# Recurrent and convolution mixing layer with gated feed-forward, embedding gate, norms

A Trainium2 kernel in raw Bass for eight cores, and a series of changes to it. Each change is traced through the code, then its result is given.

The kernel builds a list of operations per engine; `P.op` records readers and writers on `Res` objects and turns them into semaphore waits, and `P.alias` hands the recorded accesses of one resource to another that shares its bytes. `run_tasks` walks a task list, and `wget` keeps four weight slots of `wsl` loading on the pool queue ahead of the matmuls that use them. The phases are an input norm, an mLSTM and short convolution into `yT`, an output projection into `xres`, a feed-forward in three groups through `aT`, and a gated embedding term added in `pg_task`. `pg_task` handles 512 columns at a time and defers the update of `xres` and `acc` by one step through the list `late` and `ple_rest`. `final_rs` and `final_ops` then normalise each half of `xres` and store it from the sync queue.

## The inputs

The reference program's inputs, by name, type and shape, before any split over the cores:

~~~text
x: float32 [4, 2048, 2048]
p: float32 [1, 4, 2048, 256]
norm_mix_g: float32 [1, 2048]
w_in: float32 [1, 2048, 6152]
b_igate: float32 [1, 4]
b_fgate: float32 [1, 4]
short_conv_w: float32 [1, 3, 1024]
mh_norm_g: float32 [1, 1024]
w_out: float32 [1, 2048, 2048]
norm_ffn_g: float32 [1, 2048]
w_up: float32 [1, 2048, 11264]
ffn_conv_w: float32 [1, 3, 11264]
ffn_conv_b: float32 [1, 11264]
w_down: float32 [1, 5632, 2048]
norm_ple_g: float32 [1, 2048]
w_ple_gate: float32 [1, 2048, 2048]
w_ple_proj: float32 [1, 256, 2048]
final_norm_g: float32 [2048]
~~~

## The kernel

This version passes the check below. Parts that the changes do not touch are left out, as marked.

~~~python
import contextlib
import numpy as np
import concourse.bass as bass
import concourse.mybir as mybir
from concourse.bass_utils import run_bass_kernel_spmd
F32 = mybir.dt.float32
BF16 = mybir.dt.bfloat16
AF = mybir.ActivationFunctionType
ALU = mybir.AluOpType
EPS = 1e-6
NS = 4
N_DMA_SEMS = 8
C_G1, C_G2, C_G3, C_GF = 0, 16, 32, 48
C_SCW = 64
C_FCW = 88
C_FCB = 352
C_BIF = 440
C_GMH = 448
C_TRI = 1472
C_ONE = 1600
C_IDN = 1728
NCST = 1856
class Res:
    __slots__ = ("name", "writer", "readers", "rdma")
    def __init__(self, name):
        self.name = name
        self.writer = None
        self.readers = {}
        self.rdma = []
class Op:
    __slots__ = ("eng", "fn", "deps", "signal", "sem", "val", "is_dma")
    def __init__(self, eng, fn, is_dma):
        self.eng = eng
        self.fn = fn
        self.deps = []
        self.signal = False
        self.sem = None
        self.val = 0
        self.is_dma = is_dma
ENGS = ("pe", "act", "dve", "pool", "sp")
class Prog:
    def __init__(self, nc):
        self.nc = nc
        self.ops = {e: [] for e in ENGS}
    def op(self, eng, fn, reads=(), writes=(), dma=False):
        o = Op(eng, fn, dma)
        deps = []
        for r in reads:
            if r.writer is not None:
                deps.append(r.writer)
        for w in writes:
            if w.writer is not None:
                deps.append(w.writer)
            deps.extend(w.readers.values())
            deps.extend(w.rdma)
        seen = set()
        for d in deps:
            if id(d) in seen or d is o:
                continue
            seen.add(id(d))
            if d.eng == "pe" and eng == "pe" and not d.is_dma:
                continue
            d.signal = True
            o.deps.append(d)
        for r in reads:
            if dma:
                r.rdma.append(o)
            else:
                r.readers[eng] = o
        for w in writes:
            w.writer = o
            w.readers = {}
            w.rdma = []
        self.ops[eng].append(o)
        return o
    def alias(self, new, olds):
        for r in olds:
            for d in ([r.writer] if r.writer is not None else []) + list(r.readers.values()) + r.rdma:
                new.rdma.append(d)
    def emit(self):
        nc = self.nc
        with contextlib.ExitStack() as st:
            esem = {e: st.enter_context(nc.semaphore("s_" + e)) for e in ENGS}
            dsem = {e: [st.enter_context(nc.semaphore("d_%s%d" % (e, i))) for i in range(N_DMA_SEMS)]
                    for e in ("sp", "act", "pool")}
            for e in ENGS:
                cnt = 0
# ... lines 88 to 125 left out
            def _(eng):
                run("pe", eng)
            @block.scalar
            def _(eng):
                run("act", eng)
            @block.vector
            def _(eng):
                run("dve", eng)
            @block.gpsimd
            def _(eng):
                run("pool", eng)
            @block.sync
            def _(eng):
                run("sp", eng)
def build_nc(debug=()):
    nc = bass.Bass("TRN2", target_bir_lowering=False)
    dt_in = lambda n, s: nc.dram_tensor(n, s, F32, kind="ExternalInput").ap()
# ... lines 143 to 153 left out
    outT = nc.dram_tensor("outT", [2048, 1024], F32, kind="ExternalOutput").ap()
    dbg_out = {}
    for name, shape in debug:
        dbg_out[name] = nc.dram_tensor("dbg_" + name, list(shape), F32, kind="ExternalOutput").ap()
    kview = lambda w: w.rearrange("(k p) n -> p k n", p=128)
    w_ppv, pTv, outTv = map(kview, (w_pp, pT, outT))
    blk = lambda wb, cb, kc=16: wb[cb].rearrange("p (k n) -> p k n", k=kc)
    slab_off = {}
# ... lines 162 to 167 left out
    P = Prog(nc)
    sb = nc.alloc_sbuf_tensor
    cst = sb("cst_sb", [128, NCST], F32)
    cbf = sb("cbf", [128, 256], BF16)
    ones_bf = cbf[:, 0:128]
    ident_bf = cbf[:, 128:256]
    wsl = sb("wsl", [128, NS, 4096], BF16)
    hT = sb("hT", [128, 16, 1152], BF16)
    arena = sb("arena", [128, 16416], F32)
    yTt = sb("yT", [128, 16416], BF16)
    NE = 7296
    regE = sb("regE", [128, NE], F32)
    psA = nc.alloc_psum_tensor("psA", [128, 3, 512], F32)
    psB = nc.alloc_psum_tensor("psB", [128, 3, 512], F32)
    psC = nc.alloc_psum_tensor("psC", [128, 512], F32)
    psD = nc.alloc_psum_tensor("psD", [128, 1024], BF16)
# ... lines 184 to 189 left out
    banksB = [(psB[:, i, :], RpsB[i]) for i in range(3)]
    pools = {"tm": banksA + banksB, "fm": [(psA, RpsA), (psB, RpsB)], "tmi": 0, "fmi": 0}
    def set_pools(tm, fm):
        pools["tm"] = tm
        pools["fm"] = fm
    Rcst = Res("cst")
    Rcbf = Res("cbf")
    RhT = [Res("hT%d" % k) for k in range(16)]
    ar_bf = arena[:, :].bitcast(BF16)
    slab = [arena[:, 0:4096].rearrange("p (k n) -> p k n", k=16),
            arena[:, 4096:8192].rearrange("p (k n) -> p k n", k=16)]
    Rslab = [Res("slab0"), Res("slab1")]
    slab_p = [arena[:, 2048 * i:2048 * (i + 1)].rearrange("p (k n) -> p k n", k=16) for i in range(4)]
    Rslab_p = [Res("slabp%d" % i) for i in range(4)]
    k_tm = ar_bf[:, 0:4608].rearrange("p (t n) -> p t n", t=9)
    vw = ar_bf[:, 4608:13824].rearrange("p (t h n) -> p t h n", t=9, h=4)
    kT = ar_bf[:, 13824:18432].rearrange("p (h n) -> p h n", h=4)
    qT = ar_bf[:, 18432:23040].rearrange("p (h n) -> p h n", h=4)
    og = ar_bf[:, 23040:32256].rearrange("p (t n) -> p t n", t=9)
    k_tm_p = ar_bf[:, 18432:22016].rearrange("p (t n) -> p t n", t=7)
    vw_p = ar_bf[:, 22016:29184].rearrange("p (t h n) -> p t h n", t=7, h=4)
    RqT = [Res("qT%d" % h) for h in range(4)]
    RkT = [Res("kT%d" % h) for h in range(4)]
    Rk_tm = [Res("k_tm%d" % t) for t in range(9)]
    Rvw = [Res("vw%d" % t) for t in range(9)]
    Rog = [Res("og%d" % t) for t in range(9)]
    Rk_tm_p = [Res("k_tm_p%d" % t) for t in range(7)]
    Rvw_p = [Res("vw_p%d" % t) for t in range(7)]
    resAB = Rk_tm + Rvw + RkT
    resC = RqT + Rog
    resCp = Rk_tm_p + Rvw_p
    xres = arena[:, 0:16416].rearrange("p (k n) -> p k n", k=16)
    Rxres = [Res("xres%d" % k) for k in range(16)]
    yT = yTt[:, :].rearrange("p (k n) -> p k n", k=16)
    RyT = [Res("yT%d" % k) for k in range(16)]
    hTp = yTt[:, 0:16 * 896].rearrange("p (k n) -> p k n", k=16)
    RhTp = [Res("hTp%d" % k) for k in range(16)]
    aT = yTt[:, 0:16 * 1024].rearrange("p (k n) -> p k n", k=16)
    RaT = [Res("aT%d" % k) for k in range(16)]
    ppw = yTt[:, 12288:16384].rearrange("p (k n) -> p k n", k=2)
    Rppw = Res("ppw")
    pTb = sb("pTb", [128, 2048], BF16)[:, :].rearrange("p (k n) -> p k n", k=2)
    RpTb = Res("pTb")
    e_bf = regE[:, :].bitcast(BF16)
    E32 = regE[:, 0:1024].rearrange("p (h n) -> p h n", h=4)
    Cbf = e_bf[:, 2048:3072].rearrange("p (h n) -> p h n", h=4)
    Sm = e_bf[:, 3072:3584].rearrange("p (h n) -> p h n", h=4)
    ym = e_bf[:, 3584:4608]
    junk = regE[:, 2304:2560]
    so = [2560]
    def small(n):
        v = regE[:, so[0]:so[0] + n]
        so[0] += n
        return v
    class GateSet:
        def __init__(self, T, tag):
            self.T = T
            r3 = lambda v: v.rearrange("p (t n) -> p t n", t=T)
            self.gates = r3(small(8 * T))
            self.etmp = r3(small(4 * T))
            self.nlf = r3(small(4 * T))
            self.arg = r3(small(4 * T))
            self.wp = r3(small(4 * T))
            self.ebt = r3(small(4 * T))
            self.ebs = r3(small(4 * T))
            o = so[0]
            self.wpb = e_bf[:, 2 * o:2 * o + 4 * T].rearrange("p (t n) -> p t n", t=T)
            so[0] += 2 * T
            mk = lambda n: Res(n + tag)
            self.Rgates, self.Retmp, self.Rnlf, self.Rarg = mk("gates"), mk("etmp"), mk("nlf"), mk("arg")
            self.Rwp, self.Rwpb, self.Rebt, self.Rebs = mk("wp"), mk("wpb"), mk("ebt"), mk("ebs")
        def all_res(self):
            return [self.Rgates, self.Retmp, self.Rnlf, self.Rarg, self.Rwp, self.Rwpb, self.Rebt, self.Rebs]
    Gp = GateSet(7, "_p")
    Gx = GateSet(9, "_x")
    En = small(4)
    d1 = small(4); d2 = small(4); d3 = small(4); rec = small(4); cc = small(4)
    ss = small(4); t1 = small(4); t2 = small(4); lnr = small(4); rr = small(4); rowsc = small(4)
    nbf = e_bf[:, 2 * so[0]:2 * so[0] + 4]; so[0] += 2
    rs_col = small(8)
    Rrs_col = Res("rs_col")
    rs = small(512)
    assert so[0] <= 4100
    RE32 = [Res("E32_%d" % h) for h in range(4)]
# ... lines 274 to 276 left out
    Rsm = {n: Res(n) for n in "d1 d2 d3 rec cc ss t1 t2 lnr rr rowsc".split()}
    Rrs = Res("rs")
    mlstm_small_res = RE32 + RCbf + [RSm, Rym, Rjunk, REn, Rnbf, Rrs] + list(Rsm.values()) + Gp.all_res() + Gx.all_res()
    gcs = [regE[:, 4100:5129], regE[:, 5129:6158]]
# ... lines 281 to 289 left out
    Rupu = [Res("upu0"), Res("upu1")]
    rs2 = regE[:, 4140:5166]
    acc = regE[:, 5166:6192]
    tmpq = regE[:, 6192:7218]
    unr = [acc, tmpq]
    Rrs2 = Res("rs2"); Racc = Res("acc"); Rtmpq = Res("tmpq")
    Runr = [Res("unr0"), Res("unr1")]
    sgt = [regE[:, 0:512], regE[:, 512:1024]]
    ppt = [regE[:, 1024:1536], regE[:, 1536:2048]]
    Rsgt = [Res("sgt0"), Res("sgt1")]
    Rppt = [Res("ppt0"), Res("ppt1")]
    cs = lambda off, n=1: cst[:, off:off + n]
    triM = cst[:, C_TRI:C_TRI + 128]
    onesF = cst[:, C_ONE:C_ONE + 128]
# ... lines 304 to 306 left out
    def wget(i):
        while wstate["issued"] < min(i + NS, len(wq)):
            j = wstate["issued"]
            src, kc, ncol = wq[j]
            dst = wsl[:, j % NS, 0:kc * ncol].rearrange("p (k n) -> p k n", k=kc)
            o = P.op("pool", lambda e, dst=dst, src=src: e.dma_start(out=dst, in_=src),
                     writes=[Rslot[j % NS]], dma=True)
            if j < NS and wstate.get("gate") is not None:
                g = wstate["gate"]
                g.signal = True
                o.deps.append(g)
            wstate["issued"] += 1
# ... lines 319 to 321 left out
    def task(src, kc, ncol, fn):
        tasks.append(("w", (src, kc, ncol), fn))
    def call(fn):
        tasks.append(("c", None, fn))
    def run_tasks():
        for t in tasks:
            if t[0] == "w":
                wq.append(t[1])
        n = 0
        for t in tasks:
            if t[0] == "w":
                slot, rs_ = wget(n)
                n += 1
                t[2](slot, rs_)
            else:
                t[2]()
    def tap(name, ap, reads):
        if name in dbg_out:
            P.op("pool", lambda e: e.dma_start(out=dbg_out[name], in_=ap), reads=reads, writes=[Res("dbg")], dma=True)
    def rstd_from_psum(ps_ap, out_rs, Rps, Rout, div):
        P.op("act", lambda e: e.activation(out=out_rs, in_=ps_ap, func=AF.Ln, bias=EPS, scale=1.0 / div),
             reads=[Rps], writes=[Rout])
        P.op("act", lambda e: e.activation(out=out_rs, in_=out_rs, func=AF.Exp, scale=-0.5),
             reads=[Rout], writes=[Rout])
    def norm_slab(c0, s, n, goff, dst, Rdst, W=256):
        w = min(W, n - s * W)
        if W == 256:
            sl = slab[s % 2][:, :, 0:w]
            Rs = Rslab[s % 2]
        else:
            sl = slab_p[s % 4][:, :, 0:w]
            Rs = Rslab_p[s % 4]
        so_, _w = slab_off[(c0, s)]
        assert _w == w
        o = P.op("sp", lambda e: e.dma_start(out=sl, in_=xsl[:, so_:so_ + 16 * w].rearrange("p (k n) -> p k n", k=16)),
                 writes=[Rs], dma=True)
        if c0 == 0 and s == 3:
            wstate["gate"] = o
        sq = sqd[:, :, 0:w]
        P.op("act", lambda e: e.activation(out=sq, in_=sl, func=AF.Square), reads=[Rs], writes=[Rsqd])
        for k in range(16):
            P.op("pe", lambda e, k=k: e.matmul(psC[:, 0:w], lhsT=ones_bf, rhs=sqd[:, k, 0:w], start=(k == 0), stop=(k == 15)),
                 reads=[Rsqd, Rcbf], writes=[RpsC])
        rstd_from_psum(psC[:, 0:w], rs[:, 0:w], RpsC, Rrs, 2048.0)
        for k in range(16):
            if True:
                P.op("dve", lambda e, k=k: e.scalar_tensor_tensor(
                    out=dst[:, k, s * W:s * W + w], in0=sl[:, k, :], scalar=cs(goff + k), in1=rs[:, 0:w],
                    op0=ALU.mult, op1=ALU.mult), reads=[Rs, Rrs, Rcst], writes=[Rdst[k]])
            else:
                Rk = Res("slabk")
                P.op("pool", lambda e, k=k: e.tensor_scalar(out=sl[:, k, :], in0=sl[:, k, :], scalar1=cs(goff + k), scalar2=None, op0=ALU.mult),
                     reads=[Rs, Rcst], writes=[Rk])
                P.op("pool", lambda e, k=k: e.tensor_tensor(out=dst[:, k, s * 256:s * 256 + w], in0=sl[:, k, :], in1=rs[:, 0:w], op=ALU.mult),
                     reads=[Rs, Rk, Rrs], writes=[Rdst[k]])
    def prefix_slab(s):
# ... lines 378 to 380 left out
        o = P.op("sp", lambda e: e.dma_start(out=sl, in_=xsl[:, so_:so_ + 16 * 128].rearrange("p (k n) -> p k n", k=16)),
                 writes=[Rs], dma=True)
        if s == 3:
            wstate["gate"] = o
# ... lines 385 to 388 left out
        P.op("dve", lambda e: e.tensor_tensor(out=hTp[:, :, 128 * s:128 * (s + 1)], in0=sl,
                                              in1=cst[:, C_G1:C_G1 + 16].unsqueeze(2).broadcast_to([128, 16, 128]), op=ALU.mult),
             reads=[Rs, Rcst], writes=RhTp)
    def prefix_rs():
        P.op("act", lambda e: e.activation(out=rs_col[:, 0:7], in_=psC[:, 64:71], func=AF.Ln, bias=EPS, scale=1.0 / 2048.0),
             reads=[RpsC], writes=[Rrs_col])
        P.op("act", lambda e: e.activation(out=rs_col[:, 0:7], in_=rs_col[:, 0:7], func=AF.Exp, scale=-0.5),
             reads=[Rrs_col], writes=[Rrs_col])
    def sumsq_hook(f, col0, w, first):
        if first:
            P.op("act", lambda e: e.activation(out=acc[:, 0:w], in_=xres[:, f, col0:col0 + w], func=AF.Square),
                 reads=[Rxres[f]], writes=[Racc])
        else:
            P.op("act", lambda e: e.activation(out=tmpq[:, 0:w], in_=xres[:, f, col0:col0 + w], func=AF.Square),
                 reads=[Rxres[f]], writes=[Rtmpq])
            P.op("dve", lambda e: e.tensor_tensor(out=acc[:, 0:w], in0=acc[:, 0:w], in1=tmpq[:, 0:w], op=ALU.add),
                 reads=[Racc, Rtmpq], writes=[Racc])
    def next_bank():
        tm = pools["tm"]
        b = tm[pools["tmi"] % len(tm)]
        pools["tmi"] += 1
        return b
    def next_group():
        fm = pools["fm"]
        g = fm[pools["fmi"] % len(fm)]
        pools["fmi"] += 1
        return g
    def tok_major_proj(slot, Rs, src, Rsrc, tile_list, ncol, evac):
        for t in tile_list:
            ps, Rp = next_bank()
            for k in range(16):
                P.op("pe", lambda e, k=k, t=t, ps=ps: e.matmul(ps[:, 0:ncol], lhsT=src[:, k, t * 128:(t + 1) * 128],
                                                                rhs=slot[:, k, 0:ncol], start=(k == 0), stop=(k == 15)),
                     reads=[Rsrc[k], Rs], writes=[Rp])
            evac(t, ps[:, 0:ncol], Rp)
# ... lines 424 to 437 left out
    def gate_math(G):
        T = G.T
# ... lines 440 to 458 left out
    def if_task(G, src, Rsrc, rsc=None):
        T = G.T
# ... lines 461 to 478 left out
    def v_task(G, src, Rsrc, vwb, Rvwb, h, rsc=None):
        def consume(slot, Rs):
            def evac(t, ps, Rp):
                if rsc is None:
                    P.op("dve", lambda e: e.tensor_scalar(out=vwb[:, t, h, :], in0=ps, scalar1=G.wp[:, t, h:h + 1], scalar2=None,
                                                          op0=ALU.mult), reads=[Rp, G.Rwp], writes=[Rvwb[t]])
                else:
                    P.op("dve", lambda e: e.tensor_scalar(out=vwb[:, t, h, :], in0=ps, scalar1=rsc[:, t:t + 1], scalar2=G.wp[:, t, h:h + 1],
                                                          op0=ALU.mult, op1=ALU.mult), reads=[Rp, G.Rwp, Rrs_col], writes=[Rvwb[t]])
            tok_major_proj(slot, Rs, src, Rsrc, range(G.T), 256, evac)
        task(blk(w_in_b, 16 + h), 16, 256, consume)
# ... lines 490 to 492 left out
            def evac(t, ps, Rp):
                if rsc is None:
                    P.op("act", lambda e: e.activation(out=kb[:, t, 256 * j:256 * (j + 1)], in_=ps, func=AF.Copy),
                         reads=[Rp], writes=[Rkb[t]])
                else:
                    P.op("act", lambda e: e.activation(out=kb[:, t, 256 * j:256 * (j + 1)], in_=ps, func=AF.Identity, scale=rsc[:, t:t + 1]),
                         reads=[Rp, Rrs_col], writes=[Rkb[t]])
# ... lines 500 to 511 left out
    def q_task(j):
        def consume(slot, Rs):
            for jj in range(2):
                h = 2 * j + jj
                ps, Rb = feat_major_proj(slot, Rs, jj, hT, RhT, 16, qk_slices)
                P.op("act", lambda e, ps=ps, h=h: e.activation(out=qT[:, h, :].rearrange("p (s n) -> p s n", s=3),
                                                                in_=ps[:, :, 0:384], func=AF.Identity, scale=float(128 ** -0.5)),
                     reads=Rb, writes=[RqT[h]])
        task(blk(w_in_b, 12 + j), 16, 256, consume)
    def o_task(j):
        def consume(slot, Rs):
            def evac(t, ps, Rp):
                P.op("act", lambda e: e.activation(out=junk[:, 0:256], in_=ps, func=AF.Sigmoid), reads=[Rp], writes=[Rjunk])
                P.op("dve", lambda e: e.tensor_tensor(out=og[:, t, 256 * j:256 * (j + 1)], in0=junk[:, 0:256],
                                                      in1=cst[:, C_GMH + 256 * j:C_GMH + 256 * (j + 1)], op=ALU.mult),
                     reads=[Rjunk, Rcst], writes=[Rog[t]])
            tok_major_proj(slot, Rs, hT, RhT, range(9), 256, evac)
        task(blk(w_in_b, 20 + j), 16, 256, consume)
# ... lines 530 to 533 left out
    def prev_ebt(G, T):
        if T > 0:
            return G.ebt[:, T - 1, :], G.Rebt
        return Gp.ebt[:, 6, :], Gp.Rebt
    def mlstm_part1(G, T):
# ... lines 539 to 555 left out
        S = Rsm
# ... lines 557 to 576 left out
    def mlstm_transposes(T):
        for j in range(8):
            P.op("pe", lambda e, j=j: e.transpose(psD[:, j * 128:(j + 1) * 128], ym[:, j * 128:(j + 1) * 128], ident_bf),
                 reads=[Rym, Rcbf], writes=[RpsD])
        if T == 0:
            i0, n, src0 = 0, 2, 126
        else:
            i0, n, src0 = 2 + 128 * (T - 1), 128, 0
        P.op("act", lambda e: e.activation(out=yT[:, 8:16, i0:i0 + n],
                                           in_=psD[:, :].rearrange("p (j n) -> p j n", j=8)[:, :, src0:src0 + n], func=AF.Copy),
             reads=[RpsD], writes=RyT[8:16])
# ... lines 588 to 641 left out
    def conv_task(kind, b, split):
        st = {}
        col = {"gc": 4, "u": 8, "gb": 0}[kind] + b
        def consume(slot, Rs):
            st["slot"], st["Rs"] = slot, Rs
            conv_chunk(kind, b, 0, slot, Rs)
            if not split:
                conv_chunk(kind, b, 1, slot, Rs)
        task(blk(w_in_b, col), 16, 256, consume)
        if split:
            return lambda: conv_chunk(kind, b, 1, st["slot"], st["Rs"])
        return None
    def setup():
        P.op("sp", lambda e: e.dma_start(out=cst[:, :], in_=cst_d[:, :]), writes=[Rcst], dma=True)
        P.op("dve", lambda e: e.tensor_copy(out=cbf[:, 0:128], in_=cst[:, C_ONE:C_ONE + 128]), reads=[Rcst], writes=[Rcbf])
        P.op("dve", lambda e: e.tensor_copy(out=cbf[:, 128:256], in_=cst[:, C_IDN:C_IDN + 128]), reads=[Rcst], writes=[Rcbf])
# ... lines 658 to 661 left out
    def ext_norm_alias():
        for r in Rslab:
            P.alias(r, Rslab_p)
# ... lines 665 to 672 left out
    k_task(Gp, hTp, RhTp, k_tm_p, Rk_tm_p, 1, False, rs_col)
    call(lambda: tap("hT", hT[:, 0, 0:1152], RhT))
    def phase_c_begin():
        for r in resAB:
            P.alias(r, Rslab)
        set_pools(banksB, [(psB, RpsB)])
    call(phase_c_begin)
    sweep = [lambda T=T: mlstm_update(Gp, T, k_tm_p, Rk_tm_p, vw_p, Rvw_p, T == 6) for T in range(7)]
    call(sweep[0])
    if_task(Gx, hT, RhT)
    for h in range(4):
        call(sweep[1 + h])
        v_task(Gx, hT, RhT, vw, Rvw, h)
    for j in range(2):
        call(sweep[5 + j])
        k_task(Gx, hT, RhT, k_tm, Rk_tm, j, True)
    def phase_d_begin():
        for r in resC:
            P.alias(r, resCp)
        set_pools(banksA + banksB, [(psA, RpsA), (psB, RpsB)])
    call(phase_d_begin)
    for j in range(2):
        q_task(j)
    for j in range(4):
        o_task(j)
    def phase_e_begin():
        for r in conv_res:
            P.alias(r, [Rsqd])
        for r in RyT:
            P.alias(r, RhTp)
        set_pools(banksB, [(psB, RpsB)])
    call(phase_e_begin)
    conv_list = []
    for b in range(4):
        conv_list += [("gc", b), ("u", b), ("gb", b)]
    ci = 0
    for T in range(9):
        call(lambda T=T: mlstm_part1(Gx, T))
        second = conv_task(conv_list[ci][0], conv_list[ci][1], True); ci += 1
        if T < 8:
            call(lambda T=T: mlstm_update(Gx, T, k_tm, Rk_tm, vw, Rvw, True))
        call(lambda T=T: mlstm_transposes(T))
        call(second)
        if T < 3:
            conv_task(conv_list[ci][0], conv_list[ci][1], False); ci += 1
    assert ci == 12
    call(lambda: tap("yT", yTt[:, 0:16416], RyT))
    def xreload():
        set_pools(banksA + banksB, [(psA, RpsA), (psB, RpsB)])
        for k in range(16):
            P.alias(Rxres[k], resAB + resC + Rslab)
        for k4 in range(4):
            P.op("sp", lambda e, k4=k4: e.dma_start(out=xres[:, 4 * k4:4 * k4 + 4, :],
                                                    in_=xr[:, 4104 * k4:4104 * (k4 + 1)].rearrange("p (k n) -> p k n", k=4)),
                 writes=Rxres[4 * k4:4 * k4 + 4], dma=True)
        for r in (Racc, Rtmpq, Rrs2):
            P.alias(r, conv_res + mlstm_small_res)
    call(xreload)
    x_slices = [(342 * s, 342) for s in range(3)]
    own_slices = [(0, 512), (512, 512)]
# ... lines 733 to 736 left out
    def table_preload():
        P.op("act", lambda e: e.activation(out=regE[:, 4110:4111], in_=cst[:, C_ONE:C_ONE + 1], func=AF.Ln), reads=[Rcst], writes=[Rtl])
    def pre_scale(f, col0, w, goff):
        P.op("act", lambda e: e.activation(out=hT[:, f, 0:w], in_=xres[:, f, col0:col0 + w], func=AF.Identity, scale=cs(goff + f)),
             reads=[Rxres[f], Rcst], writes=[RhT[f]])
    def sumsq_finish(slices, Rout):
        for si, (s0, w) in enumerate(slices):
            P.op("pe", lambda e, s0=s0, w=w: e.matmul(psC[:, 0:w], lhsT=onesF, rhs=acc[:, s0:s0 + w], start=True, stop=True),
                 reads=[Racc, Rcst], writes=[RpsC])
            rstd_from_psum(psC[:, 0:w], rs2[:, s0:s0 + w], RpsC, Rout[si], 2048.0)
    def wout_task(b):
        def consume(slot, Rs):
            if b == 0:
                table_preload()
            for j in range(2):
                f = 2 * b + j
                ps, Rb = feat_major_proj(slot, Rs, j, yT, RyT, 16, x_slices)
                P.op("dve", lambda e, ps=ps, f=f: e.tensor_tensor(out=three(xres[:, f, :]), in0=ps[:, :, 0:342],
                                                                  in1=three(xres[:, f, :]), op=ALU.add),
                     reads=Rb + [Rxres[f]], writes=[Rxres[f]])
                pre_scale(f, 0, 1026, C_G2)
                sumsq_hook(f, 0, 1026, f == 0)
# ... lines 759 to 761 left out
    def ffn_begin():
        tap("x1", arena[:, 0:16416], Rxres)
        for si in range(3):
            P.alias(Rrs2s[si], [Rrs2])
        for r in RaT:
            P.alias(r, RyT)
        for r in Rupg + Rupu:
            P.alias(r, conv_res + mlstm_small_res)
    call(ffn_begin)
    groups = [(0, 16), (16, 16), (32, 12)]
    ust = {"n": 0}
    def conv_evac(ps, Rb, dst, Rdst, cidx):
        w0, w1, w2 = (cs(C_FCW + 3 * cidx + i) for i in range(3))
        u = unr[ust["n"] % 2]
        Ru = Runr[ust["n"] % 2]
        if ust["n"] == 0:
            sumsq_finish(x_slices, Rrs2s)
            P.alias(Runr[0], [Racc])
            P.alias(Runr[1], [Rtmpq])
        ust["n"] += 1
        P.op("dve", lambda e: e.tensor_tensor(out=three(u), in0=ps[:, :, 0:342], in1=three(rs2), op=ALU.mult),
             reads=Rb + Rrs2s, writes=[Ru])
        P.op("act", lambda e: e.activation(out=dst, in_=u[:, 2:1026], func=AF.Identity, bias=cs(C_FCB + cidx), scale=w2),
             reads=[Ru, Rcst], writes=[Rdst])
        P.op("dve", lambda e: e.scalar_tensor_tensor(out=dst, in0=u[:, 1:1025], scalar=w1, in1=dst, op0=ALU.mult, op1=ALU.add),
             reads=[Ru, Rdst, Rcst], writes=[Rdst])
        P.op("dve", lambda e: e.scalar_tensor_tensor(out=dst, in0=u[:, 0:1024], scalar=w0, in1=dst, op0=ALU.mult, op1=ALU.add),
             reads=[Ru, Rdst, Rcst], writes=[Rdst])
    def ffg_task(jj):
        def consume(slot, Rs):
            for j in range(2):
                c = 2 * jj + j
                ps, Rb = feat_major_proj(slot, Rs, j, hT, RhT, 16, x_slices)
                conv_evac(ps, Rb, upg[j], Rupg[j], c)
                P.op("act", lambda e, j=j: e.activation(out=upg[j], in_=upg[j], func=AF.Silu),
                     reads=[Rupg[j]], writes=[Rupg[j]])
        task(blk(w_up_b, jj), 16, 256, consume)
    def ffu_task(jj, g0):
        def consume(slot, Rs):
            for j in range(2):
                c = 2 * jj + j
                ps, Rb = feat_major_proj(slot, Rs, j, hT, RhT, 16, x_slices)
                conv_evac(ps, Rb, upu[j], Rupu[j], 44 + c)
                P.op("dve", lambda e, j=j, c=c: e.tensor_tensor(out=aT[:, c - g0, :], in0=upg[j], in1=upu[j], op=ALU.mult),
                     reads=[Rupg[j], Rupu[j]], writes=[RaT[c - g0]])
        task(blk(w_up_b, 22 + jj), 16, 256, consume)
    def wdown_evac(f, ps, Rb, last):
        P.op("dve", lambda e: e.tensor_tensor(out=two(xres[:, f, 2:1026]), in0=ps[:, 0:2, 0:512],
                                              in1=two(xres[:, f, 2:1026]), op=ALU.add),
             reads=Rb[0:2] + [Rxres[f]], writes=[Rxres[f]])
        if last:
            pre_scale(f, 2, 1024, C_G3)
            sumsq_hook(f, 2, 1024, f == 0)
    def wdown_task(g0, gn, cb, last):
        def consume(slot, Rs):
            if last and cb == 0:
                table_preload()
                P.alias(Racc, Runr)
                P.alias(Rtmpq, Runr)
            if cb == 0:
                grp = [next_group(), next_group()]
                for k in range(gn):
                    for j in range(2):
                        for si, (c0, w) in enumerate(own_slices):
                            P.op("pe", lambda e, k=k, j=j, si=si, c0=c0, w=w: e.matmul(
                                grp[j][0][:, si, 0:w], lhsT=slot[:, k, j * 128:(j + 1) * 128], rhs=aT[:, k, c0:c0 + w],
                                start=(k == 0), stop=(k == gn - 1)),
                                 reads=[Rs, RaT[k]], writes=[grp[j][1][si]])
                for j in range(2):
                    wdown_evac(j, grp[j][0], grp[j][1], last)
            else:
                for j in range(2):
                    f = 2 * cb + j
                    ps, Rb = feat_major_proj(slot, Rs, j, aT, RaT[0:gn], gn, own_slices)
                    wdown_evac(f, ps, Rb, last)
        task(blk(w_down_b, cb, 44)[:, g0:g0 + gn, :], gn, 256, consume)
    def ple_loads():
        P.alias(Rppw, RaT[12:16])
        P.op("pool", lambda e: e.dma_start(out=ppw, in_=w_ppv[:, :, :]), writes=[Rppw], dma=True)
        P.op("pool", lambda e: e.dma_start(out=pTb, in_=pTv[:, :, :]), writes=[RpTb], dma=True)
    for gi, (g0, gn) in enumerate(groups):
        for jj in range(g0 // 2, (g0 + gn) // 2):
            ffg_task(jj)
            ffu_task(jj, g0)
        if gi == len(groups) - 1:
            call(ple_loads)
        for cb in range(8):
            wdown_task(g0, gn, cb, gi == len(groups) - 1)
    Rx2 = [[Res("x2_%d_%d" % (f, sl_)) for sl_ in range(2)] for f in range(16)]
    Racc2 = [Res("acc2_0"), Res("acc2_1")]
    Rrs3 = [Res("rs3_0"), Res("rs3_1")]
    Rrsf = [Res("rsf_0"), Res("rsf_1")]
    def ple_begin():
        tap("x2", arena[:, 0:16416], Rxres)
        for r in Rsgt + Rppt:
            P.alias(r, Rupg + Rupu)
        for f in range(16):
            for sl_ in range(2):
                P.alias(Rx2[f][sl_], [Rxres[f]])
        for sl_ in range(2):
            P.alias(Rrs3[sl_], Rrs2s)
    call(ple_begin)
    pairs = [((psA[:, 0, :], RpsA[0]), (psA[:, 1, :], RpsA[1])),
             ((psA[:, 2, :], RpsA[2]), (psB[:, 0, :], RpsB[0])),
             ((psB[:, 1, :], RpsB[1]), (psB[:, 2, :], RpsB[2]))]
    pr = {"i": 0}
    tq = [tmpq[:, 0:512], tmpq[:, 512:1024]]
    Rtq = [Res("tq0"), Res("tq1")]
    late = []
    def ple_rest():
        if not late:
            return
        f, s, bi, pp_, Rp = late.pop()
        xs = xres[:, f, 2 + 512 * s:2 + 512 * (s + 1)]
        P.op("dve", lambda e: e.tensor_tensor(out=ppt[bi], in0=pp_[:, 0:512], in1=sgt[bi], op=ALU.mult),
             reads=[Rp, Rsgt[bi]], writes=[Rppt[bi]])
        P.op("dve", lambda e: e.tensor_tensor(out=xs, in0=xs, in1=ppt[bi], op=ALU.add),
             reads=[Rppt[bi], Rx2[f][s]], writes=[Rx2[f][s]])
        a_ = acc[:, 512 * s:512 * (s + 1)]
        if f == 0:
            P.op("act", lambda e: e.activation(out=a_, in_=xs, func=AF.Square), reads=[Rx2[f][s]], writes=[Racc2[s]])
        else:
            P.op("act", lambda e: e.activation(out=tq[bi], in_=xs, func=AF.Square), reads=[Rx2[f][s]], writes=[Rtq[bi]])
            P.op("pool", lambda e: e.tensor_tensor(out=a_, in0=a_, in1=tq[bi], op=ALU.add),
                 reads=[Racc2[s], Rtq[bi]], writes=[Racc2[s]])
    def pg_task(b, s):
        def consume(slot, Rs):
            for j in range(2):
                f = 2 * b + j
                (pg_, Rg), (pp_, Rp) = pairs[pr["i"] % 3]
                bi = pr["i"] % 2
                pr["i"] += 1
                for k in range(16):
                    P.op("pe", lambda e, k=k, pg_=pg_, j=j: e.matmul(pg_[:, 0:512], lhsT=slot[:, k, j * 128:(j + 1) * 128],
                                                                     rhs=hT[:, k, 512 * s:512 * (s + 1)], start=(k == 0), stop=(k == 15)),
                         reads=[Rs, RhT[k]], writes=[Rg])
                for k in range(2):
                    P.op("pe", lambda e, k=k, pp_=pp_, f=f: e.matmul(pp_[:, 0:512], lhsT=ppw[:, k, f * 128:(f + 1) * 128],
                                                                     rhs=pTb[:, k, 512 * s:512 * (s + 1)], start=(k == 0), stop=(k == 1)),
                         reads=[Rppw, RpTb], writes=[Rp])
                if pr["i"] == 1:
                    sumsq_finish(own_slices, Rrs3)
                    for sl_ in range(2):
                        P.alias(Racc2[sl_], [Racc])
                        P.alias(Rtq[sl_], [Rtmpq])
                P.op("dve", lambda e, pg_=pg_, bi=bi: e.tensor_tensor(out=sgt[bi], in0=pg_[:, 0:512], in1=rs2[:, 512 * s:512 * (s + 1)], op=ALU.mult),
                     reads=[Rg, Rrs3[s]], writes=[Rsgt[bi]])
                P.op("act", lambda e, bi=bi: e.activation(out=sgt[bi], in_=sgt[bi], func=AF.Sigmoid), reads=[Rsgt[bi]], writes=[Rsgt[bi]])
                ple_rest()
                late.append((f, s, bi, pp_, Rp))
        task(blk(w_pg_b, b), 16, 256, consume)
    def final_rs(s):
        P.op("pe", lambda e: e.matmul(psC[:, 0:512], lhsT=onesF, rhs=acc[:, 512 * s:512 * (s + 1)], start=True, stop=True),
             reads=[Racc2[s], Rcst], writes=[RpsC])
        P.alias(Rrsf[s], [Rrs3[s]])
        rstd_from_psum(psC[:, 0:512], rs2[:, 512 * s:512 * (s + 1)], RpsC, Rrsf[s], 2048.0)
    def final_ops(s, ks, pool_ks=()):
        for k in ks:
            xs = xres[:, k, 2 + 512 * s:2 + 512 * (s + 1)]
            if k in pool_ks:
                P.op("pool", lambda e, xs=xs: e.tensor_tensor(out=xs, in0=xs, in1=rs2[:, 512 * s:512 * (s + 1)], op=ALU.mult),
                     reads=[Rx2[k][s], Rrsf[s]], writes=[Rx2[k][s]])
                P.op("act", lambda e, k=k, xs=xs: e.activation(out=xs, in_=xs, func=AF.Identity, scale=cs(C_GF + k)),
                     reads=[Rx2[k][s], Rcst], writes=[Rx2[k][s]])
            else:
                P.op("dve", lambda e, k=k, xs=xs: e.scalar_tensor_tensor(out=xs, in0=xs, scalar=cs(C_GF + k), in1=rs2[:, 512 * s:512 * (s + 1)],
                                                                         op0=ALU.mult, op1=ALU.mult),
                     reads=[Rx2[k][s], Rrsf[s], Rcst], writes=[Rx2[k][s]])
            P.op("sp", lambda e, k=k, xs=xs: e.dma_start(out=outTv[:, k, 512 * s:512 * (s + 1)], in_=xs),
                 reads=[Rx2[k][s]], writes=[Res("o")], dma=True)
    for b in range(8):
        pg_task(b, 0)
    early = [[], [0, 1], [2, 3], [4, 5], [6, 7], [8, 9], [10, 11, 12], [13, 14, 15]]
    for b in range(8):
        pg_task(b, 1)
        if b == 0:
            call(lambda: final_rs(0))
        call(lambda b=b: final_ops(0, early[b]))
    call(ple_rest)
    call(table_preload)
    call(lambda: final_rs(1))
    call(lambda: final_ops(1, range(16), (2, 5, 8, 11, 14)))
    def finish():
        Rfin = Res("fin")
        for o in P.ops["sp"]:
            if o.is_dma:
                Rfin.rdma.append(o)
        P.op("sp", lambda e: e.nop(), writes=[Rfin])
    call(finish)
    run_tasks()
    P.emit()
    return nc
def _consts(norm_mix_g, norm_ffn_g, norm_ple_g, final_norm_g, short_conv_w, ffn_conv_w, ffn_conv_b,
            b_igate, b_fgate, mh_norm_g):
    c = np.zeros((128, NCST), np.float32)
    pc = lambda v: np.ascontiguousarray(np.asarray(v, np.float32).reshape(-1, 128).T)
    c[:, C_G1:C_G1 + 16] = pc(norm_mix_g)
    c[:, C_G2:C_G2 + 16] = pc(norm_ffn_g)
    c[:, C_G3:C_G3 + 16] = pc(norm_ple_g)
    c[:, C_GF:C_GF + 16] = pc(final_norm_g)
    scw = np.asarray(short_conv_w, np.float32).reshape(3, 8, 128)
    c[:, C_SCW:C_SCW + 24] = scw.transpose(2, 1, 0).reshape(128, 24)
    fcw = np.asarray(ffn_conv_w, np.float32).reshape(3, 88, 128)
    c[:, C_FCW:C_FCW + 264] = fcw.transpose(2, 1, 0).reshape(128, 264)
    c[:, C_FCB:C_FCB + 88] = pc(ffn_conv_b)
    c[:, C_BIF:C_BIF + 4] = np.asarray(b_igate, np.float32).reshape(1, 4)
    c[:, C_BIF + 4:C_BIF + 8] = np.asarray(b_fgate, np.float32).reshape(1, 4)
    c[:, C_GMH:C_GMH + 1024] = np.asarray(mh_norm_g, np.float32).reshape(1, 1024)
    c[:, C_TRI:C_TRI + 128] = np.triu(np.ones((128, 128), np.float32))
    c[:, C_ONE:C_ONE + 128] = 1.0
    c[:, C_IDN:C_IDN + 128] = np.eye(128, dtype=np.float32)
    return c
def make_in_maps(x, p, norm_mix_g, w_in, b_igate, b_fgate, short_conv_w, mh_norm_g, w_out,
                 norm_ffn_g, w_up, ffn_conv_w, ffn_conv_b, w_down, norm_ple_g, w_pg, w_pp, final_norm_g):
    x = np.asarray(x, np.float32)
    p = np.asarray(p, np.float32)
    cst = _consts(norm_mix_g[0], norm_ffn_g[0], norm_ple_g[0], final_norm_g, short_conv_w[0], ffn_conv_w[0],
                  ffn_conv_b[0], b_igate[0], b_fgate[0], mh_norm_g[0])
    def blocked(w, nb):
        w = np.asarray(w, np.float32)
        kc = w.shape[0] // 128
        return np.ascontiguousarray(w.reshape(kc, 128, nb, 256).transpose(2, 1, 0, 3)).reshape(nb, 128, kc * 256)
# ... lines 984 to 1029 left out
~~~

## The check

Each version is built for the chip and then run in the instruction-level simulator with its race detector on. The run must end, and the outputs must be finite and agree with the reference within bounds. A version can fail by a data race (a PSUM bank conflict among them), a semaphore race, a deadlock, NaN or inf, wrong values, a read of memory that it has not written, or a refusal by the build. The simulator fills memory that was never written with NaN and refuses most reads of bytes that still belong to an earlier tile.

## Change 1, to the kernel above

~~~diff
--- before.py
+++ after.py
@@ -843,8 +843,6 @@
         for jj in range(g0 // 2, (g0 + gn) // 2):
             ffg_task(jj)
             ffu_task(jj, g0)
-        if gi == len(groups) - 1:
-            call(ple_loads)
         for cb in range(8):
             wdown_task(g0, gn, cb, gi == len(groups) - 1)
     Rx2 = [[Res("x2_%d_%d" % (f, sl_)) for sl_ in range(2)] for f in range(16)]
@@ -853,6 +851,10 @@
     Rrsf = [Res("rsf_0"), Res("rsf_1")]
     def ple_begin():
         tap("x2", arena[:, 0:16416], Rxres)
+        P.alias(Rppw, RaT)
+        P.alias(RpTb, RaT)
+        P.op("pool", lambda e: e.dma_start(out=ppw, in_=w_ppv[:, :, :]), writes=[Rppw], dma=True)
+        P.op("pool", lambda e: e.dma_start(out=pTb, in_=pTv[:, :, :]), writes=[RpTb], dma=True)
         for r in Rsgt + Rppt:
             P.alias(r, Rupg + Rupu)
         for f in range(16):
~~~

The change moves the loads of `ppw` and `pTb` from `ple_loads`, ahead of the last `wdown_task` group, into `ple_begin`, with aliases to all of `RaT`. Two things are to be checked: whether the `ppw` load is ordered after every access to the `aT` bytes it overwrites, and whether its wait on the pool queue leaves every weight load from `wget` that earlier matmuls need already issued.

`ppw` covers `yTt` columns 12288 to 16384, chunks 12 to 15 of `aT`; `pTb` has its own allocation. `P.alias(Rppw, RaT)` copies the writer and readers of all 16 chunks into `Rppw.rdma`, and the load's `writes=[Rppw]` turns them into waits. Those include a matmul of the last group, since its tasks read `RaT[k]` for `k` below 12. It follows every matmul of group `(16, 16)`, the last that used chunks 12 to 15. The Trainium skill's page "TensorE: Matmul & The Clock Gate" states that matmuls complete in program order, so the overwritten chunks have been read. The matmuls into `pp_` carry `reads=[Rppw, RpTb]` and wait for both loads.

Call the last `wdown_task` weight index L. `wget(L)` issues up to index L+3 before that task's matmuls are recorded, and `ple_begin` runs after it. Weight L and those of `pg_task` 0, 1 and 2 therefore stand ahead of the `ppw` load on the pool queue. Index L+4 stands behind it, and is needed only by `pg_task(3, 0)`. The awaited matmuls need nothing queued behind the load, so no circle closes.

Verdict: it passes the check.

Result: the version passed the check.

## Change 2, to the kernel above

~~~diff
--- before.py
+++ after.py
@@ -903,7 +903,6 @@
                     sumsq_finish(own_slices, Rrs3)
                     for sl_ in range(2):
                         P.alias(Racc2[sl_], [Racc])
-                        P.alias(Rtq[sl_], [Rtmpq])
                 P.op("dve", lambda e, pg_=pg_, bi=bi: e.tensor_tensor(out=sgt[bi], in0=pg_[:, 0:512], in1=rs2[:, 512 * s:512 * (s + 1)], op=ALU.mult),
                      reads=[Rg, Rrs3[s]], writes=[Rsgt[bi]])
                 P.op("act", lambda e, bi=bi: e.activation(out=sgt[bi], in_=sgt[bi], func=AF.Sigmoid), reads=[Rsgt[bi]], writes=[Rsgt[bi]])
~~~

The change removes the `P.alias` call that passes the accesses recorded on `Rtmpq` to the two `Rtq` resources. Two things are to be checked: whether the last vector-engine read of `tmpq` in `sumsq_hook` is ordered before the first scalar-engine write to `tq`, and whether each later write to `tq[bi]` is ordered after the pool engine's previous read of it.

The last vector read of `tmpq` is the add in `sumsq_hook` for `f` equal to 15, which also writes `Racc`. At `pr["i"] == 1`, `sumsq_finish(own_slices, Rrs3)` records a matmul with `reads=[Racc, Rcst]`, so the tensor engine waits for that add. The `AF.Ln` on the scalar engine then reads `RpsC` and waits for the matmul. `late` is still empty there; the second `ple_rest` pops `f == 0`, which writes `a_`, and the third pops `f == 1` and is the first to write `tq`. That `AF.Square` stands behind the `AF.Ln` on the scalar queue, which the Trainium skill's page "PSUM — Partial Sum Buffer" calls strict FIFO. The chain add, matmul, `AF.Ln`, `AF.Square` orders the write without the alias.

The pool add carries `reads=[Racc2[s], Rtq[bi]]`, so it is stored in `Rtq[bi].readers`. The next `AF.Square` into `tq` with the same `bi` has `writes=[Rtq[bi]]` and takes that reader as a wait. These records belong to `Rtq` itself and do not come from `Rtmpq`, so every reuse stays ordered.

Verdict: it passes the check.

Result: the version passed the check.

## Change 3, to the kernel above

~~~diff
--- before.py
+++ after.py
@@ -915,18 +915,12 @@
              reads=[Racc2[s], Rcst], writes=[RpsC])
         P.alias(Rrsf[s], [Rrs3[s]])
         rstd_from_psum(psC[:, 0:512], rs2[:, 512 * s:512 * (s + 1)], RpsC, Rrsf[s], 2048.0)
-    def final_ops(s, ks, pool_ks=()):
+    def final_ops(s, ks):
         for k in ks:
             xs = xres[:, k, 2 + 512 * s:2 + 512 * (s + 1)]
-            if k in pool_ks:
-                P.op("pool", lambda e, xs=xs: e.tensor_tensor(out=xs, in0=xs, in1=rs2[:, 512 * s:512 * (s + 1)], op=ALU.mult),
-                     reads=[Rx2[k][s], Rrsf[s]], writes=[Rx2[k][s]])
-                P.op("act", lambda e, k=k, xs=xs: e.activation(out=xs, in_=xs, func=AF.Identity, scale=cs(C_GF + k)),
-                     reads=[Rx2[k][s], Rcst], writes=[Rx2[k][s]])
-            else:
-                P.op("dve", lambda e, k=k, xs=xs: e.scalar_tensor_tensor(out=xs, in0=xs, scalar=cs(C_GF + k), in1=rs2[:, 512 * s:512 * (s + 1)],
-                                                                         op0=ALU.mult, op1=ALU.mult),
-                     reads=[Rx2[k][s], Rrsf[s], Rcst], writes=[Rx2[k][s]])
+            P.op("dve", lambda e, k=k, xs=xs: e.scalar_tensor_tensor(out=xs, in0=xs, scalar=cs(C_GF + k), in1=rs2[:, 512 * s:512 * (s + 1)],
+                                                                      op0=ALU.mult, op1=ALU.mult),
+                 reads=[Rx2[k][s], Rrsf[s], Rcst], writes=[Rx2[k][s]])
             P.op("sp", lambda e, k=k, xs=xs: e.dma_start(out=outTv[:, k, 512 * s:512 * (s + 1)], in_=xs),
                  reads=[Rx2[k][s]], writes=[Res("o")], dma=True)
     for b in range(8):
@@ -937,10 +931,9 @@
         if b == 0:
             call(lambda: final_rs(0))
         call(lambda b=b: final_ops(0, early[b]))
-    call(ple_rest)
     call(table_preload)
     call(lambda: final_rs(1))
-    call(lambda: final_ops(1, range(16), (2, 5, 8, 11, 14)))
+    call(lambda: final_ops(1, range(16)))
     def finish():
         Rfin = Res("fin")
         for o in P.ops["sp"]:
~~~

The change makes `final_ops` use the vector engine for every chunk, dropping `pool_ks`, and removes the `call(ple_rest)` after the last `pg_task` loop. Two things are to be checked: whether each output `dma_start` is ordered after the `scalar_tensor_tensor` that writes its `xs`, and whether every entry put in `late` has been applied to `xres` and `acc` before `final_rs(1)` runs.

Each `scalar_tensor_tensor` in `final_ops` has `writes=[Rx2[k][s]]`, and the output `dma_start` after it has `reads=[Rx2[k][s]]`. `P.op` makes the DMA wait for that vector operation, for all 16 chunks alike. The vector operation itself waits for `Rrsf[s]`. The stores are ordered.

`pg_task` calls `ple_rest()` before `late.append((f, s, bi, pp_, Rp))`, so each step applies the entry of the step before. Two halves of 8 tasks with 2 values of `j` make 32 appends and 32 calls, and the first call finds `late` empty: 31 entries are applied. Entry `f = 15`, `s = 0` is popped in `pg_task(0, 1)`, ahead of `final_rs(0)`. Entry `f = 15`, `s = 1` is left, because the removed `call(ple_rest)` was the one that took it.

So `xres[:, 15, 514:1026]` never receives its gated term, and `acc[:, 512:1024]` holds the squares of 15 chunks. `final_rs(1)` still divides by 2048, so the second half's scale is too large for every chunk, and chunk 15 is also missing its addend.

Verdict: it gives wrong values.

Result: the version gave wrong values.

~~~text
output 0 (4, 2048, 2048): relative error 6.679e-02 (under 2e-2 is asked for); farthest at (3, 1633, 1979): -0.8748217225074768 for -3.856961727142334
~~~
